# A change to a kernel

A Trainium2 kernel in Tile for eight cores. Each change is traced through the code before it is run; then its result is given, and at the end why.

## The inputs

From the reference program:

~~~python
D_MODEL = 1024
BATCH = 1
SEQ = 1024
DEPTH = 2
CHUNK = 64
EPS = 1e-6
D_CONV = D_MODEL // 2
N_CONV_GROUPS = 4
CONV_WIDTH = 31
D_POOL = D_MODEL // 2
POOL_WINDOWS = (2, 4, 8, 16)
N_POOL_GROUPS = len(POOL_WINDOWS)
POOL_GROUP = D_POOL // N_POOL_GROUPS
HG_HEADS = 8
HG_DK = D_MODEL // HG_HEADS
HG_DV = HG_DK
D_HG = HG_HEADS * HG_DK
D_FF = -(-8 * D_MODEL // (3 * 256)) * 256
N_EVEN = (DEPTH + 1) // 2
N_ODD = DEPTH // 2
kernel_name = "hybrid_conformer_pool_hgrn2_trunk"
_drawn_inputs = setup_float32
def setup_float32(seed: int = 0) -> dict:
    key = jax.random.key(0)
    ks = jax.random.split(key, 20)
    nrm = lambda k, shape, s: jax.random.normal(k, shape, jnp.float32) * s
    gain = lambda k, shape: 1.0 + 0.05 * jax.random.normal(k, shape, jnp.float32)
    d_in0 = 2 * D_CONV + D_POOL
    return {
        "x": jax.random.normal(ks[0], (BATCH, SEQ, D_MODEL), jnp.float32),
        "norm_mix_g": gain(ks[1], (DEPTH, D_MODEL)),
        "norm_ffn_g": gain(ks[2], (DEPTH, D_MODEL)),
        "final_g": gain(ks[3], (D_MODEL,)),
        "cp_w_in": nrm(ks[4], (N_EVEN, D_MODEL, d_in0), D_MODEL ** -0.5),
        "cp_dw_w": nrm(ks[5], (N_EVEN, CONV_WIDTH, D_CONV), CONV_WIDTH ** -0.5),
        "cp_dw_b": nrm(ks[6], (N_EVEN, D_CONV), 0.01),
        "cp_ln_g": gain(ks[7], (N_EVEN, D_CONV)),
        "cp_ln_b": nrm(ks[8], (N_EVEN, D_CONV), 0.01),
        "cp_pool_w": nrm(ks[9], (N_EVEN, N_POOL_GROUPS, POOL_GROUP, POOL_GROUP), POOL_GROUP ** -0.5),
        "cp_pool_scale": gain(ks[10], (N_EVEN, D_POOL)),
        "cp_w_out": nrm(ks[11], (N_EVEN, D_CONV + D_POOL, D_MODEL), (D_CONV + D_POOL) ** -0.5),
        "hg_w_in": nrm(ks[12], (N_ODD, D_MODEL, 4 * D_HG), D_MODEL ** -0.5),
        "hg_lb_logits": nrm(ks[13], (DEPTH, D_HG), 0.1),
        "hg_gn_g": gain(ks[14], (N_ODD, D_HG)),
        "hg_w_out": nrm(ks[15], (N_ODD, D_HG, D_MODEL), D_HG ** -0.5),
        "ffn_w1": nrm(ks[16], (DEPTH, D_MODEL, D_FF), D_MODEL ** -0.5),
        "ffn_w3": nrm(ks[17], (DEPTH, D_MODEL, D_FF), D_MODEL ** -0.5),
        "ffn_w2": nrm(ks[18], (DEPTH, D_FF, D_MODEL), D_FF ** -0.5),
    }
def setup_float32(seed=0):
    import zlib
    import numpy as np
    out = dict(_drawn_inputs(seed))
    spreads = {}
    factors = {'cp_dw_b': 4.37, 'cp_ln_b': 8.0, 'hg_gn_g': 2.713}
    for name, (base, spread) in spreads.items():
        noise = np.random.default_rng([zlib.crc32(name.encode()), seed]).standard_normal(out[name].shape)
        drawn = base * np.exp(spread * noise) if base else spread * noise
        out[name] = __import__('jax').numpy.asarray(drawn.astype(out[name].dtype))
    for name, factor in factors.items():
        out[name] = (out[name] * factor).astype(out[name].dtype)
    return out
def setup_inputs():
    return {k: jnp.asarray(v).astype(jnp.bfloat16) for k, v in setup_float32(0).items()}
~~~

## The kernel

This version passes the check below. Parts that the changes do not touch are left out, as marked.

~~~python
import numpy as np
import ml_dtypes
import concourse.bass as bass
from concourse import mybir
from concourse.libnrt import PhysicalAddress, get_dma_mask_from_physical
from concourse.replica_groups import logical_to_physical_core_id
BF = mybir.dt.bfloat16
F32 = mybir.dt.float32
U8 = mybir.dt.uint8
ALU = mybir.AluOpType
ACTF = mybir.ActivationFunctionType
ET = mybir.EngineType
G8 = [list(range(8))]
T = 256
HALO = 32
TH = T + HALO
EPS = 1e-6
NLEV = 7
def input_shard_spec():
    return {
        "hg_w_out": (None, "hbm", None),
        "ffn_w1": (None, None, "hbm"),
        "ffn_w3": (None, None, "hbm"),
        "ffn_w2": (None, "hbm", None),
        "cp_dw_w": (None, None, "hbm"),
        "cp_dw_b": (None, "hbm"),
        "cp_ln_g": (None, "hbm"),
        "cp_ln_b": (None, "hbm"),
        "cp_pool_w": (None, "hbm", None, None),
        "cp_pool_scale": (None, "hbm"),
        "hg_lb_logits": (None, "hbm"),
        "hg_gn_g": (None, "hbm"),
    }
def _tables():
    ident = np.eye(128, dtype=np.float32).astype(ml_dtypes.bfloat16)
    lm = np.zeros((128, NLEV, 64), np.uint8)
    for l in range(NLEV):
# ... lines 38 to 41 left out
    tab = np.zeros((8, 8 + 4 * 17), np.float32)
    for pid in range(8):
        s, h = pid // 2, pid % 2
        tab[pid, 0] = 1.0 if s > 0 else 0.0
        for j in range(3):
            tab[pid, 1 + j] = 1.0 if j < s else 0.0
            tab[pid, 4 + j] = 0.0 if j < s else 1.0
        inv = tab[pid, 8:].reshape(2, 2, 17)
        t = np.arange(16) + T * s
        wins = ((2, 4), (8, 16))
        for a in range(2):
            for b in range(2):
                w = wins[a][b]
                inv[a, b, 0] = 1.0 / w if a == h else 0.0
                inv[a, b, 1:] = w / np.minimum(t + 1, w)
    return ident, lm, tab
def bc(ap, shape):
    return ap.to_broadcast(list(shape))
def kernel(tc, ins, outs):
    nc = tc.nc
    out = outs[0]
    identN, lmN, flagsN = _tables()
    identD = nc.inline_tensor(identN, name="identc")
    lmD = nc.inline_tensor(lmN, name="lmaskc")
    flagsD = nc.inline_tensor(flagsN, name="flagsc")
    psp = nc.sync.partition_id()
    s_sp = nc.sync.snap(psp // 2)
    h_sp = nc.sync.snap(psp % 2)
    def mm(o, l, r, start, stop):
        nc.tensor.matmul(o, l, r, start=start, stop=stop, skip_group_check=True)
    with (
        tc.sbuf_pool(name="pers", bufs=1) as P,
        tc.psum_pool(name="ps", bufs=8) as PS,
    ):
        def psum(dt=F32, shape=(128, 512)):
            return PS.tile(list(shape), dt, name="ps", tag="ps")
        ident = P.tile([128, 128], BF, name="ident")
        halfid = P.tile([128, 128], BF, name="halfid")
        ones = P.tile([128, 128], BF, name="ones")
        pmask = P.tile([128, 2, 64], BF, name="pmask")
        lmask = P.tile([128, NLEV, 64], U8, name="lmask")
        flags = P.tile([128, 76], F32, name="flags")
        vec = P.tile([128, 114], F32, name="vec")
        h = [P.tile([128, T], F32, name=f"h{i}") for i in range(8)]
        hb = [P.tile([128, T], BF, name=f"hb{i}") for i in range(8)]
        sq = [P.tile([128, T], BF, name=f"sq{i}") for i in range(8)]
        rstd = P.tile([128, T], F32, name="rstd")
        partT = P.tile([128, 8, T], BF, name="partT")
        recv = [P.tile([128, 8, T], BF, name=f"recv{j}") for j in range(3)]
        gT = [P.tile([128, T], BF, name=f"gT{i}") for i in range(11)]
        stS = P.tile([128, 4], F32, name="stS")
        stR = P.tile([128, 4], F32, name="stR")
        lst = P.tile([128, 520], BF, name="lst")
        lrv = P.tile([128, 3, 520], BF, name="lrv")
        def ffn_weights(l):
            d = {}
            for nm, src in (("w1", ins["ffn_w1"]), ("w3", ins["ffn_w3"])):
                v = src[l].rearrange("(k p) f -> p k f", p=128)
                d[nm + "a"] = P.tile([128, 8, 640], BF, name=f"{nm}a_{l}", tag=nm + "a")
                d[nm + "b"] = P.tile([128, 8, 768], BF, name=f"{nm}b_{l}", tag=nm + "b")
                d[nm + "v"] = v
            return d
        def ffn_down_weights(d, l):
            v = ins["ffn_w2"][l].rearrange("(k p) f -> p k f", p=128)
            d["w2a"] = P.tile([128, 11, 512], BF, name=f"w2a_{l}", tag="w2a")
            d["w2b"] = P.tile([128, 11, 512], BF, name=f"w2b_{l}", tag="w2b")
            d["w2v"] = v
        def gate_dma(dst, src, anchor):
            i = nc.sync.dma_start(out=dst, in_=src)
            if anchor is not None:
                tc.add_manual_dep(i.ins, anchor.ins.name, mybir.DependencyInfo(mybir.DependencyClass.Sync, mybir.DependencyReason.DATA), reason="pace")
        def load_up(d, part_, anchor, names=("w1", "w3")):
            for nm in names:
                lo, hi = (0, 640) if part_ == "a" else (640, 1408)
                gate_dma(d[nm + part_][:], d[nm + "v"][:, :, lo:hi], anchor)
        def load_down(d, anchor):
            gate_dma(d["w2a"][:], d["w2v"][:, :, 0:512], anchor)
            gate_dma(d["w2b"][:], d["w2v"][:, :, 512:1024], anchor)
        tick = P.tile([128, 4], BF, name="tick")
        tock = P.tile([128, 8, 4], BF, name="tock")
        if True:
            semi = [0]
            def nsem():
                semi[0] += 1
                return cc.sems[semi[0] - 1]
            def send_sib(dst, src, lsem):
                sem = nsem()
                for arm in tc.SwitchCoreId([ET.Pool], n=128):
                    me = arm.pa.phys
                    to = me ^ 1
                    pa = PhysicalAddress.from_phys(to)
                    mask = get_dma_mask_from_physical(me, to)
                    cc.remote_dma(dst, src, remote_sem=sem, pid=pa.pnc, routing_id=pa.rid, dma_engine_mask=mask, local_sem=lsem)
                cc.wait_inc(sem, 16, acquire=[dst])
            def sent(lsem, n, src):
                cc.wait_inc(lsem, 16 * n, acquire_for_writing=[src], block_collective=True)
            def send_state():
                sem, ls = nsem(), nsem()
                for arm in tc.SwitchCoreId([ET.Pool], n=512):
                    me = int(arm) % 128
                    rank = arm.logical % 8
                    phys = [logical_to_physical_core_id(arm.logical - rank + r, arm.node_id_4) for r in range(8)]
                    for r in range(rank + 2, 8, 2):
                        pa = PhysicalAddress.from_phys(phys[r], node_id=arm.node_id_4)
                        mask = get_dma_mask_from_physical(me, phys[r])
                        cc.remote_dma(lrv[:, rank // 2, :], lst[:], remote_sem=sem, pid=pa.pnc, routing_id=pa.rid, dma_engine_mask=mask, local_sem=ls)
                    got = sum(get_dma_mask_from_physical(phys[r], me).bit_count() for r in range(rank % 2, rank, 2))
                    if got:
                        cc.wait_inc(sem, got, acquire=[lrv[:]])
                return ls
            def state_sent(ls):
                for arm in tc.SwitchCoreId([ET.Pool], n=512):
                    me = int(arm) % 128
                    rank = arm.logical % 8
                    phys = [logical_to_physical_core_id(arm.logical - rank + r, arm.node_id_4) for r in range(8)]
                    n = sum(get_dma_mask_from_physical(me, phys[r]).bit_count() for r in range(rank + 2, 8, 2))
                    if n:
                        cc.wait_inc(ls, n, acquire_for_writing=[lst[:]], block_collective=True)
            M0cm = tc.sbuf_pool(name="m0", bufs=1)
            M0 = M0cm.__enter__()
            xin = ins["x"][0]
            xm = [M0.tile([128, 1024], BF, name=f"xm{t}") for t in range(2)]
            xh = M0.tile([HALO, 1024], BF, name="xh")
            cwi = [[M0.tile([128, 4, 256], BF, name=f"cwi{j}{a}") for a in range(2)] for j in range(3)]
            wv = ins["cp_w_in"][0].rearrange("(a k p) (j g f) -> j a g p k f", p=128, j=3, g=2, k=4)
            vr1 = M0.tile([94, 128], BF, name="vr1")
            vr2 = M0.tile([20, 128], BF, name="vr2")
            start = tc.manual_schedule(engines={ET.PE, ET.DVE, ET.Activation})
            start.__enter__()
            dumm = P.tile([128, 1], F32, name="dumm")
            warm = M0.tile([128, 512], BF, name="warm")
            mhalf = P.tile([128, 1], F32, name="mhalf")
            nc.vector.memset(dumm[:], 0.0)
            nc.vector.memset(warm[:], 0.0)
            nc.vector.memset(mhalf[:], -0.5)
            epsk = P.tile([128, 1], F32, name="epsk")
            eps1 = P.tile([128, 1], F32, name="eps1")
            nc.vector.memset(epsk[:], 1024.0 * EPS)
            nc.vector.memset(eps1[:], EPS)
            nc.vector.memset(ones[:], 1.0)
            nc.scalar.dma_start(out=ident[:], in_=identD[:, :])
            nc.scalar.activation(dumm[:], dumm[:], ACTF.Sqrt)
            xv = xin.rearrange("(s t p) d -> s p t d", t=2, p=128)
            nc.sync.dma_start(out=xm[0][:], in_=xv[bass.ds(s_sp, 1), :, 0].squeeze(0))
            pact = nc.scalar.partition_id()
            s_act = nc.scalar.snap(pact // 2)
            nc.scalar.dma_start(out=xm[1][:], in_=xv[bass.ds(s_act, 1), :, 1].squeeze(0))
            nc.scalar.dma_start(out=flags[:], in_=flagsD[bass.ds(pact, 1), :].to_broadcast([128, 76]))
            hblk = nc.sync.snap((s_sp * 8 + 31) % 32)
            nc.sync.dma_start(out=xh[:], in_=xin.rearrange("(b p) d -> b p d", p=HALO)[bass.ds(hblk, 1)].squeeze(0))
            for b in range(2):
                nc.gpsimd.dma_start(out=vr1[32 + 31 * b:63 + 31 * b, :], in_=ins["cp_dw_w"][0][:, 128 * b:128 * b + 128])
            nc.gpsimd.dma_start(out=vr1[0:16, :], in_=ins["norm_mix_g"].rearrange("l (k p) -> (l k) p", p=128))
            nc.gpsimd.dma_start(out=vr1[16:32, :], in_=ins["norm_ffn_g"].rearrange("l (k p) -> (l k) p", p=128))
            for j in (1, 0, 2):
                for a in range(2):
                    nc.sync.dma_start(out=cwi[j][a][:], in_=wv[j, a, bass.ds(h_sp, 1)].squeeze(0))
            pdve = nc.vector.partition_id()
            h_dve = nc.vector.snap(pdve % 2)
            for r, nm in ((0, "cp_dw_b"), (2, "cp_ln_g"), (4, "cp_ln_b"), (6, "cp_pool_scale")):
                nc.gpsimd.dma_start(out=vr2[r:r + 2, :], in_=ins[nm].rearrange("o (c q) -> (o c) q", q=128))
            nc.gpsimd.dma_start(out=vr2[8:16, :], in_=ins["hg_lb_logits"].rearrange("l (c q) -> (l c) q", q=128))
            nc.gpsimd.dma_start(out=vr2[16:20, :], in_=ins["hg_gn_g"].rearrange("o (c q) -> (o c) q", q=128))
            pw = M0.tile([128, 2, 128], BF, name="pw")
            nc.gpsimd.dma_start(out=pw[:], in_=ins["cp_pool_w"][0].rearrange("g c d -> c g d"))
            nc.gpsimd.dma_start(out=lmask[:], in_=lmD[:, :, :])
            cwo = M0.tile([128, 4, 1024], BF, name="cwo")
            for half in (1, 0):
                nc.sync.dma_start(out=cwo[:, 2 * half:2 * half + 2, :], in_=ins["cp_w_out"][0].rearrange("(a g k p) d -> a g p k d", a=2, g=2, p=128)[half, bass.ds(h_sp, 1)].squeeze(0))
            W0 = ffn_weights(0)
            ffn_down_weights(W0, 0)
            load_up(W0, "a", None)
            ident32 = P.tile([128, 128], F32, name="ident32")
            wps = psum()
            for _ in range(10):
                mm(wps[:], warm[:, 0:128], warm[:], True, True)
            def rpow(dst, src, scale, eps):
                n = dst.shape[1]
                nc.vector.tensor_scalar(out=dst, in0=src, scalar1=scale, scalar2=eps, op0=ALU.mult, op1=ALU.add)
                nc.gpsimd.tensor_tensor(out=dst, in0=dst, in1=bc(mhalf[0:dst.shape[0], :], (dst.shape[0], n)), op=ALU.pow)
            def spread(o, col):
                n = col.shape[0]
                mm(o, bc(col, (n, 128)), ident32[0:n, 0:n], True, True)
            xn = [M0.tile([128, 1024], BF, name=f"xn{t}") for t in range(3)]
            xss = [M0.tile([128, 1], F32, name=f"xss{t}") for t in range(3)]
            hb0 = M0.tile([128, 8, TH], BF, name="hb0")
# ... lines 228 to 230 left out
            diag = [M0.tile([128, 31, 128], BF, name=f"diag{b}") for b in range(2)]
            wdw = M0.tile([128, 62], BF, name="wdw")
            dleft = [[(0, j) for j in range(31)] + [(1, j) for j in range(31)]]
            dleft = dleft[0]
            def diag_act(n):
                for _ in range(min(n, len(dleft))):
                    b, j = dleft.pop(0)
                    nc.scalar.activation(diag[b][:, j, :], ident[:], ACTF.Copy, scale=vec[:, 32 + 31 * b + j:33 + 31 * b + j])
            def diag_dve(n):
                n = min([n, len(dleft)] + [sum(1 for q in dleft if q[0] == dleft[0][0])] if dleft else [0])
                if n:
                    b, j = dleft[0]
                    del dleft[:n]
                    c = 31 * b + j
                    nc.vector.tensor_tensor(out=diag[b][:, j:j + n, :], in0=bc(ident[:].unsqueeze(1), (128, n, 128)), in1=bc(wdw[:, c:c + n].unsqueeze(2), (128, n, 128)), op=ALU.mult)
            xs2 = M0.tile([128, 6], F32, name="xs2")
            dgx = [M0.tile([128, 128], BF, name=f"dgx{t}") for t in range(3)]
            def stat_sq(t):
                nc.scalar.activation(xn[t][:, 0:512], xsrc[t][:, 0:512], ACTF.Square, accum_out=xs2[:, 2 * t:2 * t + 1])
                nc.vector.scalar_tensor_tensor(out=xn[t][:, 512:1024], in0=xsrc[t][:, 512:1024], scalar=1.0, in1=xsrc[t][:, 512:1024], op0=ALU.mult, op1=ALU.mult, accum_out=xs2[:, 2 * t + 1:2 * t + 2])
            def stat_add(t):
                nc.vector.tensor_scalar(out=xs2[:, 2 * t + 1:2 * t + 2], in0=xs2[:, 2 * t + 1:2 * t + 2], scalar1=1.0 / 1024, scalar2=EPS, op0=ALU.mult, op1=ALU.add)
                nc.scalar.activation(xss[t][:], xs2[:, 2 * t:2 * t + 1], ACTF.Sqrt, scale=1.0 / 1024, bias=xs2[:, 2 * t + 1:2 * t + 2])
            def stat_halo():
                nc.scalar.activation(xn[2][0:HALO, :], xh[:], ACTF.Square, accum_out=xs2[0:HALO, 4:5])
                nc.scalar.activation(xss[2][0:HALO, :], xs2[0:HALO, 4:5], ACTF.Sqrt, scale=1.0 / 1024, bias=eps1[0:HALO, :])
            def stat_diag(t):
                n = xnum[t]
                nc.vector.reciprocal(xss[t][0:n, :], xss[t][0:n, :])
                if t == 2:
                    nc.vector.tensor_scalar(out=dgx[t][0:n, 0:n], in0=ident[0:n, 0:n], scalar1=xss[t][0:n, :], scalar2=flags[0:n, 0:1], op0=ALU.mult, op1=ALU.mult)
                else:
                    nc.vector.tensor_scalar(out=dgx[t][:], in0=ident[:], scalar1=xss[t][:], scalar2=None, op0=ALU.mult)
            def xtrans(t):
                n = xnum[t]
                r = []
                for a in range(1 if t == 2 else 2):
                    pt = psum()
                    for k in range(8 if t == 2 else 4):
                        kk_ = 4 * a + k
                        mm(pt[:, k * n:(k + 1) * n], xsrc[t][0:n, kk_ * 128:(kk_ + 1) * 128], dgx[t][0:n, 0:n], True, True)
                    r.append(pt)
                return r
            def xscale(t, pts):
                n = xnum[t]
                w = xoff[t]
                for a, pt in enumerate(pts):
                    m = 8 // len(pts)
                    if a == 1 and t == 1:
                        for k in range(m):
                            nc.scalar.activation(hb0[:, m + k, w:w + n], pt[:, k * n:(k + 1) * n], ACTF.Copy, scale=vec[:, m + k:m + k + 1])
                    else:
                        nc.vector.tensor_tensor(out=hb0[:, m * a:m * a + m, w:w + n], in0=pt[:, 0:m * n].rearrange("p (k t) -> p k t", t=n), in1=bc(vec[:, m * a:m * a + m].unsqueeze(2), (128, m, n)), op=ALU.mult)
            vps = psum(BF, (128, 1024))
            nc.tensor.transpose(vps[:, 0:94], vr1[:], ident[0:94, 0:94])
            for _ in range(2):
                mm(wps[:], warm[:, 0:128], warm[:], True, True)
            stat_sq(0)
            stat_add(0)
            stat_sq(1)
            stat_diag(0)
            xp0 = xtrans(0)
            stat_add(1)
            nc.vector.tensor_copy(vec[:, 0:94], vps[:, 0:94])
            stat_halo()
            stat_diag(1)
            xp1 = xtrans(1)
            nc.gpsimd.memset(lrv[:], 0.0)
            nc.gpsimd.memset(tick[:], 0.0)
            shared = [r[:] for r in recv] + [stR[:], lrv[:], tock[:]]
            cc1 = tc.collective(replica_groups=G8, shared_outs=shared, sems=28)
            cc = cc1.__enter__()
            xscale(0, xp0)
            zps = {}
            def zmm(js, lo, hi):
                for j in js:
                    if j not in zps:
                        zps[j] = psum()
                    for k in range(8):
                        mm(zps[j][:, lo:hi], cwi[j // 2][k // 4][:, k % 4, (j % 2) * 128:(j % 2) * 128 + 128], hb0[:, k, lo:hi], k == 0, k == 7)
            zmm((2, 3), HALO, HALO + 128)
            xscale(1, xp1)
            stat_diag(2)
            xp2 = xtrans(2)
            xscale(2, xp2)
            zmm((2, 3), HALO + 128, TH)
            zmm((2, 3), 0, HALO)
            wdwc = nc.vector.tensor_copy(wdw[:], vps[:, 32:94])
            load_up(W0, "b", wdwc, ("w1",))
            nc.vector.tensor_scalar(out=vec[:, 8:32], in0=vec[:, 8:32], scalar1=32.0, scalar2=None, op0=ALU.mult)
            nc.scalar.activation(dumm[:], dumm[:], ACTF.Tanh)
            idp = ident[:].rearrange("p (b two) -> p b two", two=2)
            nc.vector.tensor_copy(pmask[:, 0], idp[:, :, 0])
            nc.vector.tensor_tensor(out=pmask[:, 1], in0=idp[:, :, 0], in1=idp[:, :, 1], op=ALU.add)
            rtok = P.tile([128, 2], F32, name="rtok")
            qeps = P.tile([128, 4], F32, name="qeps")
            rden = P.tile([128, 2], F32, name="rden")
            def rms_k(st, k, fast=False):
                for t in range(2):
                    mm(st[:, t:t + 1], sq[k][:, 128 * t:128 * t + 128], ones[:, 0:1], k == 0 and t == 0, k == 7)
                if k == 7 and fast:
                    nc.scalar.activation(rden[:], st[:, 0:2], ACTF.Sqrt, bias=epsk[:])
                    nc.scalar.activation(dumm[:], dumm[:], ACTF.Silu)
                    nc.vector.reciprocal(rtok[:], rden[:])
                    for a in range(2):
                        nc.gpsimd.tensor_tensor(out=qeps[:, 2 * a:2 * a + 2], in0=rden[:], in1=rden[:], op=ALU.mult)
                    nc.gpsimd.tensor_scalar(out=qeps[:], in0=qeps[:], scalar1=128.0 * EPS, scalar2=None, op0=ALU.mult)
                elif k == 7:
                    rpow(rtok[:], st[:, 0:2], 1.0, 1024.0 * EPS)
            def rms_spread(fast=False):
                sb = psum()
                for t in range(2):
                    spread(sb[:, 128 * t:128 * t + 128], rtok[:, t:t + 1])
                (nc.vector.tensor_copy if fast else nc.scalar.copy)(rstd[:], sb[:, 0:T])
            zmm((0, 1, 4, 5), 0, TH)
            av = M0.tile([128, 2, TH], BF, name="av")
            gg = M0.tile([128, 2, TH], F32, name="gg")
            uu = M0.tile([128, 2, TH], F32, name="uu")
# ... lines 349 to 369 left out
            lb = P.tile([128, 4], F32, name="lb")
            oml = P.tile([128, 4], F32, name="oml")
            fa = P.tile([128, 4], F32, name="fa")
# ... lines 373 to 377 left out
            noml = P.tile([128, 4], F32, name="noml")
            nc.vector.tensor_scalar(out=noml[:], in0=oml[:], scalar1=-1.0, scalar2=None, op0=ALU.mult)
            kb0 = P.tile([128, 4], F32, name="kb0")
            nc.vector.tensor_scalar(out=kb0[:], in0=fa[:], scalar1=-1.0, scalar2=1.0, op0=ALU.mult, op1=ALU.add)
            cps = [psum(), psum()]
            ac = M0.tile([128, 2, T], BF, name="ac")
            ac2 = M0.tile([128, 2, T], BF, name="ac2")
            def conv(b):
                for j in range(31):
                    mm(cps[b][:, 0:T], diag[b][:, j, :], av[:, b, 2 + j:2 + j + T], j == 0, j == 30)
                nc.scalar.activation(ac[:, b], cps[b][:, 0:T], ACTF.Identity, scale=0.5, bias=vec[:, 94 + b:95 + b])
                nc.scalar.activation(ac2[:, b], cps[b][:, 0:T], ACTF.Square, scale=0.5, bias=vec[:, 94 + b:95 + b])
            conv(0)
            acc = M0.tile([128, 2, T], F32, name="pa0")
            ww = [uu]
            for i, sh in enumerate((1, 2, 4, 8)):
                dst = M0.tile([128, 2, TH], F32, name=f"win{i}")
# ... lines 395 to 398 left out
            dd = M0.tile([128, 2, T], BF, name="dd")
            inv4 = flags[:, 8:76].rearrange("p (a b n) -> p a b n", a=2, b=2)
            for b in range(2):
                w0, w1 = ww[1 + b], ww[3 + b]
                for a, w_ in enumerate((w0, w1)):
                    nc.vector.tensor_tensor(out=w_[:, b, HALO:HALO + 16], in0=w_[:, b, HALO:HALO + 16], in1=inv4[:, a, b, 1:17], op=ALU.mult)
                nc.vector.scalar_tensor_tensor(out=acc[:, b], in0=w0[:, b, HALO:TH], scalar=inv4[:, 0, b, 0:1], in1=uu[:, b, HALO:TH], op0=ALU.mult, op1=ALU.subtract)
                nc.vector.scalar_tensor_tensor(out=dd[:, b], in0=w1[:, b, HALO:TH], scalar=inv4[:, 1, b, 0:1], in1=acc[:, b], op0=ALU.mult, op1=ALU.add)
            conv(1)
            pps = psum()
            pT = M0.tile([128, 2, T], BF, name="pT")
            for b in range(2):
                mm(pps[:, b * T:(b + 1) * T], pw[:, b], dd[:, b], True, True)
            sps = psum()
            for t in range(2):
                for q_, src in enumerate((ac, ac2)):
                    for b in range(2):
                        c = 2 * q_ + t
                        mm(sps[:, c:c + 1], src[:, b, 128 * t:128 * t + 128], ones[:, 0:1], b == 0, b == 1)
            nc.vector.tensor_copy(stS[:], sps[:, 0:4])
            lsem = nsem()
            send_sib(stR[:], stS[:], lsem)
            sent(lsem, 1, stS[:])
            for b in range(2):
                nc.scalar.activation(pT[:, b], pps[:, b * T:(b + 1) * T], ACTF.Copy, scale=vec[:, 100 + b:101 + b])
            cops = [psum() for _ in range(5)]
            KMAP = {0: (0, 0), 1: (1, 0), 2: (2, 0), 3: (2, 1), 4: (3, 0), 5: (3, 1), 6: (4, 0), 7: (4, 1)}
            def pool_out(i):
                for n_, kb in enumerate((2, 3)):
                    for k in sorted(KMAP):
                        if KMAP[k][0] == i:
                            a = KMAP[k][1]
                            mm(cops[i][:, a * T:(a + 1) * T], cwo[:, kb, k * 128:(k + 1) * 128], pT[:, kb % 2], n_ == 0 and a == 0, False)
            mu = M0.tile([128, 2], F32, name="mu")
            rs = M0.tile([128, 2], F32, name="rs")
            aT = M0.tile([128, 2, T], BF, name="aT")
            tt = M0.tile([128, 2, T], F32, name="tt")
            lnadd = nc.vector.tensor_tensor(out=stS[:], in0=stS[:], in1=stR[:], op=ALU.add)
            load_up(W0, "b", lnadd, ("w3",))
            nc.vector.tensor_scalar(out=mu[:], in0=stS[:, 0:2], scalar1=1.0 / 512, scalar2=None, op0=ALU.mult)
# ... lines 439 to 465 left out
            def after(i, anchor, why):
                tc.add_manual_dep(i.ins, anchor.ins.name, mybir.DependencyInfo(mybir.DependencyClass.Sync, mybir.DependencyReason.DATA), reason=why)
# ... lines 468 to 472 left out
                def view(k):
                    ps, o = banks[k]
                    return ps[:, o:o + T]
                def first(pc):
                    mms(pc, banks)
                    k0, k1 = pc[0], pc[-1] + 1
                    ps, o = banks[k0]
                    nc.scalar.copy(partT[:, k0:k1, :], ps[:, o:o + (k1 - k0) * T].rearrange("p (a t) -> p a t", a=k1 - k0))
                    send_sib(rv[:, k0:k1, :], partT[:, k0:k1, :], lsem)
                    nsent[0] += 1
                    if nsent[0] == len(pieces):
                        sent(lsem, len(pieces), partT[:])
                def resid(pc):
                    for k in pc:
                        nc.vector.tensor_tensor(out=h[k][:], in0=view(k), in1=res(k), op=ALU.add)
                def second(pc):
                    for k in pc:
                        last_add[0] = nc.vector.tensor_tensor(out=h[k][:], in0=h[k][:] if res else view(k), in1=rv[:, k, :], op=ALU.add)
                        sc = vec[:, gcol + k:gcol + k + 1]
                        if k % 2 == 0 or k == 1:
                            nc.vector.tensor_scalar(out=hb[k][:], in0=h[k][:], scalar1=sc, scalar2=None, op0=ALU.mult)
                        else:
                            nc.scalar.activation(hb[k][:], h[k][:], ACTF.Copy, scale=sc)
                        nc.scalar.square(sq[k][:], h[k][:])
                def addx(pc):
                    for k in pc:
                        for t in range(2):
                            mm(view(k)[:, 128 * t:128 * t + 128], xm[t][:, k * 128:(k + 1) * 128], ident[:], False, False)
# ... lines 501 to 507 left out
            def order(text):
                return [(c[0], int(c[1])) for c in text.split()]
# ... lines 510 to 514 left out
            def cp_out(pc, banks):
                for k in pc:
                    banks[k] = (cops[KMAP[k][0]], KMAP[k][1] * T)
                for kb in (0, 1):
                    for k in pc:
                        i, a = KMAP[k]
                        mm(cops[i][:, a * T:(a + 1) * T], cwo[:, kb, k * 128:(k + 1) * 128], aT[:, kb], False, kb == 1)
# ... lines 522 to 525 left out
            H = Hcm.__enter__()
            hwv = ins["hg_w_in"][0].rearrange("(k p) (j g f) -> j g p k f", p=128, j=4, g=2)
            hw = {}
            for nm, j in (("f", 1), ("q", 0)):
                hw[nm] = H.tile([128, 8, 512], BF, name="hw" + nm, tag={"f": "hwfg", "q": "hwq"}[nm])
                gate_dma(hw[nm][:], hwv[j, bass.ds(h_sp, 1)].squeeze(0), last_add[0])
            tmpb = [P.tile([128, T], F32, name=f"tmpb{i}") for i in range(3)]
            tmp3 = [P.tile([128, T], BF, name=f"tmp3_{i}") for i in range(3)]
            slb = [P.tile([128, T], BF, name=f"slb{i}") for i in range(3)]
            def hk(k):
                return hb[k][:]
            def ffn_up(W, NA):
                def col(nm, f, k):
                    if f < 5:
                        return W[nm + "a"][:, k, f * 128:(f + 1) * 128]
                    return W[nm + "b"][:, k, (f - 5) * 128:(f - 4) * 128]
                def act(f, ps):
                    t1, sl, t3 = tmpb[f % 3], slb[f % 3], tmp3[f % 3]
                    nc.vector.tensor_tensor(out=t1[:], in0=ps[:, 0:T], in1=rstd[:], op=ALU.mult)
                    last_silu[0] = silus[f] = nc.scalar.activation(sl[:], t1[:], ACTF.Silu)
                    nc.vector.tensor_tensor(out=t3[:], in0=ps[:, T:2 * T], in1=rstd[:], op=ALU.mult)
                    nc.vector.tensor_tensor(out=gT[f][:], in0=t3[:], in1=sl[:], op=ALU.mult)
# ... lines 548 to 574 left out
            inc = cc.remote_dma_broadcast_einops(tock[:], tick[:], remote_sem=tsem, repeat="R p f -> S p R f")
            cc.wait_inc(tsem, inc, acquire=[tock[:]])
            def ffn0_down(pc, banks):
                ps = psum()
                for a, k in enumerate(pc):
                    banks[k] = (ps, a * T)
                    w2 = W0["w2a"] if k < 4 else W0["w2b"]
                    c = (k % 4) * 128
                    for f in range(11):
                        mm(ps[:, a * T:(a + 1) * T], w2[:, f, c:c + 128], gT[f][:], f == 0, f == 10)
            finish(ffn0_down, P5, O5, 8, 1, lambda k: h[k][:])
            hw["i"] = H.tile([128, 8, 512], BF, name="hwi", tag="hwio")
            gate_dma(hw["i"][:], hwv[2, bass.ds(h_sp, 1)].squeeze(0), last_add[0])
            hw["g"] = H.tile([128, 8, 512], BF, name="hwg", tag="hwfg")
            gate_dma(hw["g"][:], hwv[3, bass.ds(h_sp, 1)].squeeze(0), last_add[0])
            ffn_down_weights(W1, 1)
            fF = H.tile([128, 4, T], F32, name="fF")
            kk0 = H.tile([128, 4, T], BF, name="kk0")
            th = H.tile([128, 4, T], F32, name="th", tag="th")
            tg = H.tile([128, 4, T], F32, name="tg", tag="th")
            V = H.tile([128, 2, 512], BF, name="V")
            qb = H.tile([128, 4, T], BF, name="qb")
            ql = [H.tile([128, 2, T], BF, name=f"ql{p}") for p in range(2)]
            gate = H.tile([128, 4, T], BF, name="gate")
            sct = H.tile([128, 2, 4, 128], BF, name="sct")
            sc2 = H.tile([128, 4, 128], BF, name="sc2")
            def keep(n):
                ps = psum()
                for _ in range(n):
                    mm(ps[:, 0:128], ident[:], ident[:], True, True)
            def proj(nm, p, between=None):
                ps = psum()
                for k in range(8):
                    if k == 5 and between is not None:
                        between()
                    for a in range(2):
                        hd = 2 * p + a
                        mm(ps[:, a * T:(a + 1) * T], hw[nm][:, k, hd * 128:(hd + 1) * 128], hk(k), k == 0 and a == 0, k == 7)
                return ps
            def v2(ps):
                return ps[:].rearrange("p (a t) -> p a t", a=2)
            hgm = tc.manual_schedule(engines={ET.DVE, ET.Activation, ET.Pool})
            hgm.__enter__()
            es = H.tile([128, 4, 16], F32, name="es")
# ... lines 619 to 644 left out
            def tlevel():
                v = Tm[-1].rearrange("p (b two) -> p b two", two=2)
                n = v.shape[1]
                tn = H.tile([128, n], F32, name=f"tm{len(Tm)}")
                nc.vector.tensor_tensor(out=tn[:], in0=v[:, :, 0], in1=v[:, :, 1], op=ALU.mult)
                Tm.append(tn[:])
            def eslevel(l):
                m = 1 << (l - 4)
                ev = es[:].rearrange("p h (b two m) -> p (h b) two m", two=2, m=m)[:, :, 0, :]
                tv = Tm[l].rearrange("p (b two) -> p b two", two=2)[:, :, 1]
                nc.vector.tensor_tensor(out=ev, in0=ev, in1=bc(tv.unsqueeze(2), (128, 64 // (2 * m), m)), op=ALU.mult)
            def halves(ap, l):
                return ap.rearrange("p h t -> p (h t)").rearrange("p (b two m) -> p b two m", two=2, m=1 << l)
            def mult(l, right):
                m = 1 << l
                tv = Tm[l].rearrange("p (b two) -> p b two", two=2)
                return bc(tv[:, :, 0 if right else 1].unsqueeze(2), (128, 4 * T // (2 * m), m))
            K8 = H.tile([128, 4, T], BF, name="k8")
            Kl = [kk0]
            def klevel(l):
                kn = H.tile([128, 4, T], BF, name=f"kl{l}")
                sv, dv = halves(Kl[-1][:], l), halves(kn[:], l)
                if l == 0:
                    hb_ = 4 * T // 4
                    for z in range(2):
                        nc.gpsimd.tensor_tensor(out=dv[:, z * hb_:(z + 1) * hb_, 0, :], in0=sv[:, z * hb_:(z + 1) * hb_, 0, :], in1=mult(l, False)[:, z * hb_:(z + 1) * hb_, :], op=ALU.mult)
                else:
                    nc.gpsimd.tensor_tensor(out=dv[:, :, 0, :], in0=sv[:, :, 0, :], in1=mult(l, False), op=ALU.mult)
                nc.scalar.copy(dv[:, :, 1, :], sv[:, :, 1, :])
                Kl.append(kn)
            def kfull():
                for t in range(2):
                    w = slice(128 * t, 128 * t + 128)
                    nc.gpsimd.tensor_tensor(out=K8[:, :, w].rearrange("p h (b m) -> p h b m", m=16), in0=Kl[4][:, :, w].rearrange("p h (b m) -> p h b m", m=16), in1=bc(es[:, :, 8 * t:8 * t + 8].unsqueeze(3), (128, 4, 8, 16)), op=ALU.mult)
            qpar = qb[:].rearrange("p h (b two) -> p h b two", two=2)
            spar = sct[:].rearrange("p a h (b two) -> p (a h) b two", two=2)
            def score_pair(odd):
                ps = psum()
                src = Kl[1] if odd else kk0
                for t in range(2):
                    for hd in range(4):
                        i = 4 * t + hd
                        mm(ps[:, i * 64:(i + 1) * 64], src[:, hd, 128 * t:128 * t + 128], qpar[:, hd, 64 * t:64 * t + 64, odd], True, True)
                nc.vector.tensor_tensor(out=spar[:, :, :, odd], in0=ps[:].rearrange("p (a b) -> p a b", a=8), in1=bc(pmask[:, odd].unsqueeze(1), (128, 8, 64)), op=ALU.mult)
# ... lines 689 to 741 left out
            def fill(n):
                for _ in range(n):
                    next(filler, None)
            def qstart(p):
                nc.vector.tensor_tensor(out=ql[p][:], in0=qb[:, 2 * p:2 * p + 2], in1=fF[:, 2 * p:2 * p + 2], op=ALU.mult)
# ... lines 747 to 777 left out
            kt = H.tile([128, 2, 4, 128], BF, name="kt")
# ... lines 779 to 791 left out
            hwo = H.tile([128, 4, 1024], BF, name="hwo", tag="hwio")
# ... lines 793 to 814 left out
            Dj = H.tile([128, 3, 4], F32, name="Dj")
            S0 = H.tile([128, 512], BF, name="S0")
            S1 = H.tile([128, 512], BF, name="S1")
# ... lines 818 to 824 left out
            oT = [H.tile([128, 2, T], BF, name=f"oT{i}") for i in range(2)]
            og = [H.tile([128, 2, T], BF, name=f"og{i}") for i in range(2)]
            osq = [H.tile([128, 2, T], BF, name=f"osq{i}") for i in range(2)]
            otk = [H.tile([128, 4], F32, name=f"otk{i}") for i in range(2)]
            def corr(src, p, last):
                for a in range(2):
                    hd = 2 * p + a
                    mm(ob[p][:, a * T:(a + 1) * T], src[:, hd * 128:(hd + 1) * 128], ql[p][:, a], False, last)
# ... lines 833 to 838 left out
            otb = [H.tile([128, 4], BF, name=f"otb{i}") for i in range(2)]
# ... lines 840 to 851 left out
            for p in range(2):
                sb = psum()
                for c in range(4):
                    mm(sb[:, 128 * c:128 * c + 128], bc(otb[p][:, c:c + 1], (128, 128)), ident[:], True, True)
                nc.vector.tensor_tensor(out=oT[p][:], in0=og[p][:], in1=v2(sb), op=ALU.mult)
            hgm.__exit__(None, None, None)
            ops_ = [psum() for _ in range(5)]
            def hg_mm(kb, d):
                i, a = KMAP[d]
                mm(ops_[i][:, a * T:(a + 1) * T], hwo[:, kb, d * 128:(d + 1) * 128], oT[kb // 2][:, kb % 2], kb == 0 and a == 0, kb == 3)
# ... lines 862 to 864 left out
            def hg_out(pc, banks):
                for k in pc:
                    banks[k] = (ops_[KMAP[k][0]], KMAP[k][1] * T)
                for kb in (2, 3):
                    for d in pc:
                        hg_mm(kb, d)
            finish(hg_out, PS5, OS5, 24, 2, lambda k: h[k][:], True)
            load_down(W1, last_add[0])
            Hcm.__exit__(None, None, None)
            Zcm = tc.sbuf_pool(name="z", bufs=1, reuse_waits="tile")
            Z = Zcm.__enter__()
            frecv = Z.tile([128, 2, 1024], BF, name="frecv")
            parts = [(0, 0, 512), (1, 512, 128), (1, 0, 256), (1, 768, 128)]
            gat = [Z.tile([128, 8, w], BF, name=f"gat{i}") for i, (_, _, w) in enumerate(parts)]
            state_sent(state_sem)
            nc.gpsimd.tensor_copy(tick[:], tock[:, 0, :])
            cc1.__exit__(None, None, None)
            cc2 = tc.collective(replica_groups=G8, shared_outs=[frecv[:]] + [g[:] for g in gat], sems=12)
            cc = cc2.__enter__()
            semi[0] = 0
            ffn_up(W1, 4)
            frow = Z.tile([128, 1024], BF, name="frow")
            nc.sync.dma_start(out=frow[:], in_=ins["final_g"][:].unsqueeze(0).to_broadcast([128, 1024]))
            hres = [Z.tile([128, T], BF, name=f"hres{i}") for i in range(8)]
            for i in range(8):
                after(nc.scalar.copy(hres[i][:], h[i][:]), silus[4], "late")
            y = Z.tile([128, 2, 1024], F32, name="y")
            fpart = Z.tile([128, 2, 1024], BF, name="fpart")
            ysq = Z.tile([128, 512], BF, name="ysq")
            ysd = Z.tile([128, 512], BF, name="ysd")
            ss = Z.tile([128, 8], F32, name="ss")
            yr = Z.tile([128, 2], F32, name="yr")
            yd = Z.tile([128, 2], F32, name="yd")
            yeps = Z.tile([128, 1], F32, name="yeps")
            epsq = Z.tile([128, 1], F32, name="epsq")
            nc.vector.memset(epsq[:], EPS * EPS)
            after(nc.vector.tensor_copy(yd[:, 0:1], frow[:, bass.ds(h_dve, 1)]), silus[4], "late")
            lsem, ls = nsem(), nsem()
            def send_root(us):
                sems = [nsem() for _ in us]
                for arm in tc.SwitchCoreId([ET.Pool], n=512):
                    me = int(arm) % 128
                    rank = arm.logical % 8
                    phys = [logical_to_physical_core_id(arm.logical - rank + r, arm.node_id_4) for r in range(8)]
                    if rank == 0:
                        n = sum(get_dma_mask_from_physical(p, me).bit_count() for p in phys[1:])
                        for u, sem in zip(us, sems):
                            cc.wait_inc(sem, n, acquire=[gat[u][:, 1:8, :]])
                    else:
                        pa = PhysicalAddress.from_phys(phys[0], node_id=arm.node_id_4)
# ... lines 915 to 917 left out
                        if us[-1] == len(parts) - 1:
                            cc.wait_inc(ls, len(parts) * mask.bit_count(), acquire_for_writing=[g[:, 0, :] for g in gat], block_collective=True)
            def put(u, anchor):
                t, c0, w = parts[u]
                ov = out.rearrange("o (s t p) c -> t p (o s) c", s=4, t=2)[t][:, :, c0:c0 + 2 * w]
                gv = gat[u][:].rearrange("p (s g) c -> p s (g c)", g=2)
                q = nc.sync.dma_start(out=ov, in_=gv)
                if anchor is not None:
                    after(q, anchor, "pace")
# ... lines 927 to 941 left out
            def up_add(u, dve=False):
                t, c0, w = units[u]
                q = nc.vector.tensor_tensor(out=y[:, t, c0:c0 + w], in0=ups[u][:, 0:w], in1=frecv[:, t, c0:c0 + w], op=ALU.add)
                v = y[:, t, c0:c0 + w]
                if dve:
                    nc.vector.scalar_tensor_tensor(out=ysd[:, 0:w], in0=v, scalar=1.0, in1=v, op0=ALU.mult, op1=ALU.mult, accum_out=ss[:, u:u + 1])
                else:
                    nc.scalar.activation(ysq[:, 0:w], v, ACTF.Square, accum_out=ss[:, u:u + 1])
                return q
            yf = Z.tile([128, 256], F32, name="yf")
            def mine(v, c0, w):
                return v[:, c0:c0 + 2 * w].rearrange("p (a c) -> p a c", a=2)[:, bass.ds(h_dve, 1), :].squeeze(1)
            def up_part(t, us):
                nc.vector.tensor_scalar(out=yr[:, t:t + 1], in0=ss[:, us[0]:us[0] + 1], scalar1=1.0 / 1024, scalar2=yeps[:], op0=ALU.mult, op1=ALU.add)
                for u in us[1:]:
                    nc.vector.scalar_tensor_tensor(out=yr[:, t:t + 1], in0=ss[:, u:u + 1], scalar=1.0 / 1024, in1=yr[:, t:t + 1], op0=ALU.mult, op1=ALU.add)
            def up_norm(t, u):
                nc.scalar.activation(yd[:, t:t + 1], ss[:, u:u + 1], ACTF.Sqrt, scale=1.0 / 1024, bias=yr[:, t:t + 1])
                nc.vector.reciprocal(yd[:, t:t + 1], yd[:, t:t + 1])
            def up_out(t):
                us = [u for u in range(len(parts)) if parts[u][0] == t]
                for u in us:
                    _, c0, w = parts[u]
                    if u == 2:
                        nc.scalar.activation(gat[u][:, 0, :], yf[:], ACTF.Copy, scale=yd[:, t:t + 1])
                    else:
                        nc.vector.scalar_tensor_tensor(out=gat[u][:, 0, :], in0=mine(y[:, t], c0, w), scalar=yd[:, t:t + 1], in1=mine(frow, c0, w), op0=ALU.mult, op1=ALU.mult)
                send_root(us)
# ... lines 970 to 999 left out
~~~

## The check

Each version is built for the chip and then run in the instruction-level simulator with its race detector on. The run must end, and the outputs must be finite and agree with the reference within bounds. A version can fail by a data race, a semaphore race, a deadlock, NaN or inf, wrong values, a read of memory that it has not written, or a refusal by the build. The simulator fills memory that was never written with NaN and refuses most reads of bytes that still belong to an earlier tile. Tile gives a tile its slot at its first write; tiles of one tag take their slots in the order in which the code first writes them, while other ready work may be reordered; a deadlock over slots is found when the kernel is built. The race detector takes semaphore waits and drains, with what follows from them, as order. Queue order serves between TensorE's matmuls and transposes, except in the row-tile case below; on another engine it does not order a compute instruction's write after an earlier compute instruction's read, whatever the distance. It also counts as data races, when nothing orders them, two engines on one PSUM bank and 32-partition quadrant, reads included; two matmuls from different row tiles of one tiling mode into one bank and quadrant; and two Pool instructions in which different Q7 cores both read or both write the same 16 partitions, the cores being counted from each operand's start partition. A wait on an engine's compute instruction covers its earlier compute instructions. Most reads of SBUF or PSUM bytes last written under another tensor's name are refused, padding included.

## Change 1, to the kernel above

~~~diff
--- before.py
+++ after.py
@@ -18,6 +18,7 @@
 NLEV = 7
 def input_shard_spec():
     return {
+        "x": (None, ("core_a", "core_b"), None),
         "hg_w_out": (None, "hbm", None),
         "ffn_w1": (None, None, "hbm"),
         "ffn_w3": (None, None, "hbm"),
@@ -64,9 +65,6 @@
     identD = nc.inline_tensor(identN, name="identc")
     lmD = nc.inline_tensor(lmN, name="lmaskc")
     flagsD = nc.inline_tensor(flagsN, name="flagsc")
-    psp = nc.sync.partition_id()
-    s_sp = nc.sync.snap(psp // 2)
-    h_sp = nc.sync.snap(psp % 2)
     def mm(o, l, r, start, stop):
         nc.tensor.matmul(o, l, r, start=start, stop=stop, skip_group_check=True)
     with (
@@ -135,6 +133,26 @@
                 cc.wait_inc(sem, 16, acquire=[dst])
             def sent(lsem, n, src):
                 cc.wait_inc(lsem, 16 * n, acquire_for_writing=[src], block_collective=True)
+            def send_halo():
+                sem, ls = nsem(), nsem()
+                for arm in tc.SwitchCoreId([ET.Pool], n=512):
+                    me = int(arm) % 128
+                    rank = arm.logical % 8
+                    phys = [logical_to_physical_core_id(arm.logical - rank + r, arm.node_id_4) for r in range(8)]
+                    if rank < 6:
+                        pa = PhysicalAddress.from_phys(phys[rank + 2], node_id=arm.node_id_4)
+                        mask = get_dma_mask_from_physical(me, phys[rank + 2])
+                        cc.remote_dma(xh[:], xm[1][128 - HALO:128, :], remote_sem=sem, pid=pa.pnc, routing_id=pa.rid, dma_engine_mask=mask, local_sem=ls)
+                    if rank >= 2:
+                        cc.wait_inc(sem, get_dma_mask_from_physical(phys[rank - 2], me).bit_count(), acquire=[xh[:]])
+                return ls
+            def halo_sent(ls):
+                for arm in tc.SwitchCoreId([ET.Pool], n=512):
+                    me = int(arm) % 128
+                    rank = arm.logical % 8
+                    phys = [logical_to_physical_core_id(arm.logical - rank + r, arm.node_id_4) for r in range(8)]
+                    if rank < 6:
+                        cc.wait_inc(ls, get_dma_mask_from_physical(me, phys[rank + 2]).bit_count(), acquire_for_writing=[xm[1][:]], block_collective=True)
             def send_state():
                 sem, ls = nsem(), nsem()
                 for arm in tc.SwitchCoreId([ET.Pool], n=512):
@@ -173,29 +191,35 @@
             mhalf = P.tile([128, 1], F32, name="mhalf")
             nc.vector.memset(dumm[:], 0.0)
             nc.vector.memset(warm[:], 0.0)
+            nc.vector.memset(xh[:], 0.0)
+            nc.vector.memset(lrv[:], 0.0)
+            nc.vector.memset(tick[:], 0.0)
             nc.vector.memset(mhalf[:], -0.5)
             epsk = P.tile([128, 1], F32, name="epsk")
             eps1 = P.tile([128, 1], F32, name="eps1")
             nc.vector.memset(epsk[:], 1024.0 * EPS)
             nc.vector.memset(eps1[:], EPS)
             nc.vector.memset(ones[:], 1.0)
+            xv = xin.rearrange("(t p) d -> p t d", t=2, p=128)
+            nc.sync.dma_start(out=xm[0][:], in_=xv[:, 0])
+            psp = nc.sync.partition_id()
+            h_sp = nc.sync.snap(psp % 2)
+            nc.scalar.dma_start(out=xm[1][:], in_=xv[:, 1])
             nc.scalar.dma_start(out=ident[:], in_=identD[:, :])
             nc.scalar.activation(dumm[:], dumm[:], ACTF.Sqrt)
-            xv = xin.rearrange("(s t p) d -> s p t d", t=2, p=128)
-            nc.sync.dma_start(out=xm[0][:], in_=xv[bass.ds(s_sp, 1), :, 0].squeeze(0))
-            pact = nc.scalar.partition_id()
-            s_act = nc.scalar.snap(pact // 2)
-            nc.scalar.dma_start(out=xm[1][:], in_=xv[bass.ds(s_act, 1), :, 1].squeeze(0))
-            nc.scalar.dma_start(out=flags[:], in_=flagsD[bass.ds(pact, 1), :].to_broadcast([128, 76]))
-            hblk = nc.sync.snap((s_sp * 8 + 31) % 32)
-            nc.sync.dma_start(out=xh[:], in_=xin.rearrange("(b p) d -> b p d", p=HALO)[bass.ds(hblk, 1)].squeeze(0))
+            shared = [r[:] for r in recv] + [stR[:], lrv[:], tock[:], xh[0:HALO, :]]
+            cc1 = tc.collective(replica_groups=G8, shared_outs=shared, sems=30)
+            cc = cc1.__enter__()
             for b in range(2):
                 nc.gpsimd.dma_start(out=vr1[32 + 31 * b:63 + 31 * b, :], in_=ins["cp_dw_w"][0][:, 128 * b:128 * b + 128])
-            nc.gpsimd.dma_start(out=vr1[0:16, :], in_=ins["norm_mix_g"].rearrange("l (k p) -> (l k) p", p=128))
-            nc.gpsimd.dma_start(out=vr1[16:32, :], in_=ins["norm_ffn_g"].rearrange("l (k p) -> (l k) p", p=128))
+            nc.scalar.dma_start(out=vr1[0:16, :], in_=ins["norm_mix_g"].rearrange("l (k p) -> (l k) p", p=128))
+            nc.scalar.dma_start(out=vr1[16:32, :], in_=ins["norm_ffn_g"].rearrange("l (k p) -> (l k) p", p=128))
+            halo_sem = send_halo()
             for j in (1, 0, 2):
                 for a in range(2):
                     nc.sync.dma_start(out=cwi[j][a][:], in_=wv[j, a, bass.ds(h_sp, 1)].squeeze(0))
+                    if (j, a) == (1, 1):
+                        nc.sync.dma_start(out=flags[:], in_=flagsD[bass.ds(psp, 1), :].to_broadcast([128, 76]))
             pdve = nc.vector.partition_id()
             h_dve = nc.vector.snap(pdve % 2)
             for r, nm in ((0, "cp_dw_b"), (2, "cp_ln_g"), (4, "cp_ln_b"), (6, "cp_pool_scale")):
@@ -258,7 +282,7 @@
                 n = xnum[t]
                 nc.vector.reciprocal(xss[t][0:n, :], xss[t][0:n, :])
                 if t == 2:
-                    nc.vector.tensor_scalar(out=dgx[t][0:n, 0:n], in0=ident[0:n, 0:n], scalar1=xss[t][0:n, :], scalar2=flags[0:n, 0:1], op0=ALU.mult, op1=ALU.mult)
+                    nc.vector.tensor_scalar(out=dgx[t][0:n, 0:n], in0=ident[0:n, 0:n], scalar1=xss[t][0:n, :], scalar2=None, op0=ALU.mult)
                 else:
                     nc.vector.tensor_scalar(out=dgx[t][:], in0=ident[:], scalar1=xss[t][:], scalar2=None, op0=ALU.mult)
             def xtrans(t):
@@ -295,11 +319,6 @@
             stat_halo()
             stat_diag(1)
             xp1 = xtrans(1)
-            nc.gpsimd.memset(lrv[:], 0.0)
-            nc.gpsimd.memset(tick[:], 0.0)
-            shared = [r[:] for r in recv] + [stR[:], lrv[:], tock[:]]
-            cc1 = tc.collective(replica_groups=G8, shared_outs=shared, sems=28)
-            cc = cc1.__enter__()
             xscale(0, xp0)
             zps = {}
             def zmm(js, lo, hi):
@@ -877,6 +896,7 @@
             parts = [(0, 0, 512), (1, 512, 128), (1, 0, 256), (1, 768, 128)]
             gat = [Z.tile([128, 8, w], BF, name=f"gat{i}") for i, (_, _, w) in enumerate(parts)]
             state_sent(state_sem)
+            halo_sent(halo_sem)
             nc.gpsimd.tensor_copy(tick[:], tock[:, 0, :])
             cc1.__exit__(None, None, None)
             cc2 = tc.collective(replica_groups=G8, shared_outs=[frecv[:]] + [g[:] for g in gat], sems=12)
~~~

### Trace

1. Hunks in order.
 - Spec: `x` split over `("core_a", "core_b")` on the sequence dim.
 - `psp`, `s_sp`, `h_sp` leave the top; `psp` and `h_sp` return after the `xm[0]` load.
 - `send_halo` and `halo_sent` are added: two semaphores, source `xm[1][96:128]`, destination `xh`.
 - DVE memsets of `xh`, `lrv`, `tick`; the two Pool memsets go.
 - `xm`, `ident`, `flags` loads are reordered; the `xh` load goes; `cc1` opens early with `xh` shared and `sems=30`; two `vr1` loads move to ACT's queue; `send_halo()` runs on Pool.
 - `stat_diag(2)` loses the `flags` factor.
 - The old `cc1` entry goes.
 - `halo_sent(halo_sem)` is placed after `state_sent`.

2. Shapes. `xv = xin.rearrange("(t p) d -> p t d", t=2, p=128)` needs 256 local rows. The old index was `s = pid // 2`, four blocks of 256. Two core axes giving four shards, beside an "hbm" axis for `pid % 2`, yield 256 rows. `xm[t]` then holds rows 128t to 128t+127 of block s, as before.

3. Which halo does each core need? The old `hblk = (8s + 31) % 32` is the last 32 rows of block s-1. The sender is rank-2, the same parity one block earlier, and it sends `xm[1][128 - HALO:128, :]`, rows 224 to 255 of its block. Rank 2 gets it from 0, rank 5 from 3, rank 7 from 5. The shape is [32, 1024] on both sides. The content agrees.

4. Ranks 0 and 1 receive nothing. `nc.vector.memset(xh[:], 0.0)` writes their bytes. The square sum is 0, the root is sqrt(1e-6) = 1e-3, the reciprocal 1000, and 0 times 1000 is 0. Removing `flags[0:n, 0:1]` therefore keeps zeros there, and for s > 0 that factor was 1.0.

5. Could the neighbour's write land before the local memset? `xh[0:HALO, :]` is in `shared_outs`, and `cc1.__enter__()` follows the memset in code. That is the readiness the kernel used for `lrv`, also memset before entry. The local read follows `acquire=[xh[:]]` on ranks 2 to 7.

6. Semaphores. `sems` goes from 28 to 30, and `send_halo` draws exactly two. Every core calls `nsem()` outside the arms, so indices agree across cores. Rank r waits for `bit_count` of the mask (r-2 to r), one sender only; `ls` is waited at the mask (r to r+2). Each sender has one target. Ranks 6 and 7 do not send and do not wait on `ls`. No foreign increment meets either wait.

7. Can the Pool waits form a ring? Each arm that sends does so before it waits, and a send reads `xm[1]`, loaded from ACT's queue. Ranks 0 and 1 send without receiving. The chain ends there, so `send_halo` itself does not hang.

8. Moved loads. `flags` is loaded on SP with `psp` and is read later by `inv4` and others under its own name, so Tile orders it. The `vr1` rows 0 to 31 arrive by ACT's queue, plain copies, and are read by the transpose of `vr1`. The memsets of `lrv` and `tick` on DVE are legal SBUF writes. `h_sp` is defined before `cwi` uses it; printed later lines use `h_sp`, not `s_sp`. These close.

9. Lifetime of the source. `xm[1]` belongs to `M0` and `lst` to `P`. `state_sent` acquires `lst[:]`, which lives all kernel long. `halo_sent` acquires `xm[1][:]` after `Hcm.__exit__` and after `Z = Zcm.__enter__()`. Is `M0` still open there? Its exit is in no printed line; lines 522 to 525 just before `H = Hcm.__enter__()` are left out.

10. Space settles it. `P`, in KiB: weights 20 + 24 + 22 = 66; `h`, `hb`, `sq` 16; `partT`, `recv` 16; `gT` 5.5; `tmpb`, `tmp3`, `slb` 6; `lrv`, `lst` 4; together about 115. `M0`: `diag` 15.5, `cwi` 12, `cwo` 8, `xn` 6, `xm`, `xh` 6, `hb0` 4.5, the `win` tiles 9, `av`, `gg`, `uu` 5.6 and more, about 70. `H`: three `hw` tags 24, `fF`, `th` 8, four or more `kl` and `k8` 10, others above 15, about 60. The sum is near 245 KiB against about 208 usable by the Trainium skill's SBUF page. `M0` must be closed and `H` must lie over it.

11. Consequence. Tile releases a tile once all its accessors are done, and the new wait counts as an access to `xm[1]`, made after `M0` closed. `xm[0]` and `xm[1]` are among the first `M0` tiles, so early `H` tiles plausibly take those bytes. Their first writes need the release of `xm[1]`; that release needs `halo_sent`; `halo_sent` stands on Pool behind `state_sent(state_sem)`, whose sends carry state computed in `H`. That is a circle: `H` space, release, late Pool wait, `H` work.

12. Could the circle be absent? If the release is fixed at the pool's exit instead, the late access names a released tile. A builder check may then refuse it; otherwise `H` overwrites the source of a remote read, with no earlier wait on `ls`. This branch gives a refusal or, if nothing orders that read before `H`'s writes, a race. It could still pass if the builder orders the send's read itself; the printed lines do not show that.

13. `xh` is likewise an `M0` tile named in `shared_outs` of a `cc1` that closes after `M0`. Its only remote write is acquired early by its receiver, so no late write remains.

14. Weighing. Halo data, counts and memsets hold. The fault is the late `acquire_for_writing=[xm[1][:]]` on a tile whose pool has been reused. By the release rule, the circle over slots is met first, when the kernel is built; a refusal for the dead tile or a race is next. The forecast is a deadlock, with moderate doubt because the `M0` exit is unprinted.

Verdict before the run: it deadlocks (chance of passing: 33 in 100).

### Result

The version deadlocked.

~~~text
concourse.bass_interp.DeadlockException: Deadlock detected!
Core 0, ins I-2227, BassTilePoolBoundary (release boundary of pool m0) from kernel.py::542 deadlocked waiting for instruction I-6057, InstRemoteWaitInc from kernel.py::155 to complete in instruction I-2227
Core 0, ins I-2227, BassTilePoolBoundary (release boundary of pool m0) from kernel.py::542 deadlocked waiting for instruction I-6334, InstRemoteWaitInc from kernel.py::155 to complete in instruction I-2227
Core 0, ins I-2227, BassTilePoolBoundary (release bo
~~~

## Trying a fix

Steps 9 to 11 found this: I-2227 is m0's release boundary, likely its unprinted exit. I-6057 and I-6334, both from kernel.py::155, are `halo_sent`'s waits on `xm[1][:]`; the third entry is cut. The wait must precede m0's exit; beside the stS exchange, printed lines guarantee that.

~~~diff
--- before.py
+++ after.py
@@ -439,4 +439,5 @@
             send_sib(stR[:], stS[:], lsem)
             sent(lsem, 1, stS[:])
+            halo_sent(halo_sem)
             for b in range(2):
                 nc.scalar.activation(pT[:, b], pps[:, b * T:(b + 1) * T], ACTF.Copy, scale=vec[:, 100 + b:101 + b])
@@ -897,5 +898,4 @@
             gat = [Z.tile([128, 8, w], BF, name=f"gat{i}") for i, (_, _, w) in enumerate(parts)]
             state_sent(state_sem)
-            halo_sent(halo_sem)
             nc.gpsimd.tensor_copy(tick[:], tock[:, 0, :])
             cc1.__exit__(None, None, None)
~~~

The source wait now stands while `M0` tiles are still in use and depends only on the halo send, so m0's release no longer waits for work that needs its space. Counts, semaphores and space stay the same. The Pool wait may hold later sends, but no halo send depends on them. The remaining doubt is `xh`: it is an `M0` tile in `shared_outs` of `cc1`, which closes after m0, and the cut message may hide that. Chance of passing: 77 in 100.

The patched version passed the check.

The run confirms that the fault is gone with the wait beside the stS exchange, and that `xh` hides no second one; it was not run on a chip. The patch cures the fault for the check and keeps the whole change. "depends only on the halo send" is too narrow: Pool also reaches the wait behind `sent(lsem, 1, stS[:])`. Given up is the freedom of later sends, which it now holds.

## Why change 1 failed

The deciding rule, as far as the message shows it, is that a pool's release boundary also waits for a late remote wait declared on one of its tiles; with `block_collective=True` that wait runs on Pool, in order behind work on `H` tiles. Before the change no remote DMA read an `M0` tile in the printed lines, and the sources `stS`, `partT` and `lst` lie in `P`, which stays open.

On a chip. The build stops while the instructions are being ordered, so no program exists and nothing reaches a chip.

The trace in hindsight. The forecast was right. Steps 9 and 11 decided it. Step 10's totals are somewhat low: the printed tiles alone give about 117 KiB for `P`, 78 for `M0` and 65 for `H`, which only strengthens its conclusion that `H` must lie over `M0`. Step 9 relied on the unprinted `M0` exit; the message's boundary of `m0`, at line 542 of the changed file, places it in the left-out lines just before `H` is entered. Step 11 guessed that early `H` tiles take those bytes; the message does not show which tiles do. Step 12's refusal or race did not come first. The patched version keeps the send, halo and counts of steps 3 to 7, so those doubts close in the simulator, and step 13's reading of `xh` agrees with its pass. Step 7 is wrong to treat the receive wait in `send_halo` as a Pool wait: without `block_collective=True`, `cc.wait_inc` only declares a count and holds no engine, and later accesses of `xh` wait for it. Its conclusion that `send_halo` does not hang stands.

To carry over. When a change makes a tile of a short-lived pool the source of a remote send, check that its blocking completion wait stands before that pool's release, and not behind Pool work that needs the released space.
